# A change to a kernel

A Trainium2 kernel in Tile for eight cores. Each change is traced through the code before it is run; then its result is given, and at the end why.

## The inputs

From the reference program:

~~~python
D_MODEL = 1024
BATCH = 1
SEQ = 256
DEPTH = 4
N_MIXERS = 3
SB_HEADS = 16
SB_HEAD_DIM = D_MODEL // SB_HEADS
SB_BLOCK = 128
SSD_EXPAND = 2
SSD_D_INNER = SSD_EXPAND * D_MODEL
SSD_HEAD_DIM = 64
SSD_HEADS = SSD_D_INNER // SSD_HEAD_DIM
SSD_GROUPS = 8
SSD_HPG = SSD_HEADS // SSD_GROUPS
SSD_STATE = 128
SSD_CONV = 4
SSD_CHUNK = 128
SSD_CONV_DIM = SSD_D_INNER + 2 * SSD_GROUPS * SSD_STATE
SSD_IN_DIM = SSD_D_INNER + SSD_CONV_DIM + SSD_HEADS
SSD_NORM_GROUP = SSD_D_INNER // SSD_GROUPS
SC_WIDTH = 3
D_FF = 2816
RMS_EPS = 1e-6
N_SB_LAYERS = (DEPTH + 2) // 3
N_SSD_LAYERS = (DEPTH + 1) // 3
N_SC_LAYERS = DEPTH // 3
kernel_name = "hybrid_sb_ssd_shortconv_macaron"
_drawn_inputs = setup_float32
def setup_float32(seed: int = 0) -> dict:
    key = jax.random.key(0)
    ks = jax.random.split(key, 24)
    f32 = jnp.float32
    def wn(k, shape, fan_in):
        return jax.random.normal(k, shape, f32) * (fan_in ** -0.5)
    def gain(k, shape):
        return 1.0 + 0.01 * jax.random.normal(k, shape, f32)
    dt0 = jnp.exp(jax.random.uniform(ks[14], (N_SSD_LAYERS, SSD_HEADS), f32)
                  * (np.log(0.1) - np.log(0.001)) + np.log(0.001))
    dt_bias = dt0 + jnp.log(-jnp.expm1(-dt0))
    return {
        "x": jax.random.normal(ks[0], (BATCH, SEQ, D_MODEL), f32),
        "ffn1_norm": gain(ks[1], (DEPTH, D_MODEL)),
        "ffn1_w_gu": wn(ks[2], (DEPTH, D_MODEL, 2 * D_FF), D_MODEL),
        "ffn1_w_down": wn(ks[3], (DEPTH, D_FF, D_MODEL), D_FF),
        "mix_norm": gain(ks[4], (DEPTH, D_MODEL)),
        "ffn2_norm": gain(ks[5], (DEPTH, D_MODEL)),
        "ffn2_w_gu": wn(ks[6], (DEPTH, D_MODEL, 2 * D_FF), D_MODEL),
        "ffn2_w_down": wn(ks[7], (DEPTH, D_FF, D_MODEL), D_FF),
        "sb_w_qkv": wn(ks[8], (N_SB_LAYERS, D_MODEL, 3 * D_MODEL), D_MODEL),
        "sb_w_o": wn(ks[9], (N_SB_LAYERS, D_MODEL, D_MODEL), D_MODEL),
        "ssd_w_in": wn(ks[10], (N_SSD_LAYERS, D_MODEL, SSD_IN_DIM), D_MODEL),
        "ssd_conv_w": wn(ks[11], (N_SSD_LAYERS, SSD_CONV, SSD_CONV_DIM), SSD_CONV),
        "ssd_conv_b": 0.01 * jax.random.normal(ks[12], (N_SSD_LAYERS, SSD_CONV_DIM), f32),
        "ssd_dt_bias": dt_bias,
        "ssd_a_log": jnp.log(jax.random.uniform(ks[15], (N_SSD_LAYERS, SSD_HEADS), f32, 1.0, 16.0)),
        "ssd_d": gain(ks[16], (N_SSD_LAYERS, SSD_HEADS)),
        "ssd_norm": gain(ks[17], (N_SSD_LAYERS, SSD_D_INNER)),
        "ssd_w_out": wn(ks[18], (N_SSD_LAYERS, SSD_D_INNER, D_MODEL), SSD_D_INNER),
        "sc_w_in": wn(ks[19], (N_SC_LAYERS, D_MODEL, 3 * D_MODEL), D_MODEL),
        "sc_conv_w": wn(ks[20], (N_SC_LAYERS, SC_WIDTH, D_MODEL), SC_WIDTH),
        "sc_w_out": wn(ks[21], (N_SC_LAYERS, D_MODEL, D_MODEL), D_MODEL),
        "final_norm": gain(ks[22], (D_MODEL,)),
    }
def setup_float32(seed=0):
    import zlib
    import numpy as np
    out = dict(_drawn_inputs(seed))
    spreads = {}
    factors = {'ffn1_norm': 5.483,
     'mix_norm': 2.973,
     'ffn2_norm': 7.427,
     'ssd_conv_b': 26.811,
     'ssd_d': 64.0,
     'ssd_norm': 56.256,
     'final_norm': 31.819}
    for name, (base, spread) in spreads.items():
        noise = np.random.default_rng([zlib.crc32(name.encode()), seed]).standard_normal(out[name].shape)
        drawn = base * np.exp(spread * noise) if base else spread * noise
        out[name] = __import__('jax').numpy.asarray(drawn.astype(out[name].dtype))
    for name, factor in factors.items():
        out[name] = (out[name] * factor).astype(out[name].dtype)
    return out
def setup_inputs():
    return {k: jnp.asarray(v).astype(jnp.bfloat16) for k, v in setup_float32(0).items()}
~~~

## The kernel

This version passes the check below.

~~~python
import numpy as np
import ml_dtypes
import concourse.bass as bass
from concourse import mybir
ACT = mybir.ActivationFunctionType
OP = mybir.AluOpType
BF = mybir.dt.bfloat16
F32 = mybir.dt.float32
SH8 = ("core_a", "core_b", "hbm")
GROUPS = [list(range(8))]
EPS = 1e-6
NEG = -1.0e30
NSUB = 12
SILU, LNEXP = "silu_and_others", "natural_log_exp_and_others"
DEPTH = 4
def input_shard_spec():
    return {
        "ffn1_w_down": (None, SH8, None),
        "ffn2_w_down": (None, SH8, None),
        "sb_w_o": (None, SH8, None),
        "ssd_w_out": (None, SH8, None),
        "sc_w_out": (None, SH8, None),
    }
class Kern:
    def __init__(self, tc, ins, outs, stack):
        self.tc, self.nc, self.ins, self.out = tc, tc.nc, ins, outs[0]
        ent = stack.enter_context
        self.cst = ent(tc.tile_pool(name="cst", bufs=1))
        self.wp = ent(tc.tile_pool(name="wts", bufs=4))
        self.w1 = ent(tc.tile_pool(name="wts1", bufs=1))
        self.act = ent(tc.tile_pool(name="act", bufs=2))
        self.ps = ent(tc.tile_pool(name="psg", bufs=4, space=bass.MemoryType.PSUM))
        self.psd = ent(tc.tile_pool(name="psd", bufs=2, space=bass.MemoryType.PSUM))
        self.pss = ent(tc.tile_pool(name="pss", bufs=2, space=bass.MemoryType.PSUM))
        self.pid = self.nc.sync.partition_id()
        self.bulk = []
        self.hooks = {}
        self.idle = []
    def defer(self, name, fn):
        self.hooks.setdefault(name, []).append(fn)
    def hook(self, name):
        for fn in self.hooks.pop(name, []):
            fn()
    def load(self, out, in_):
        d = self.nc.sync.dma_start(out, in_)
        if len(self.bulk) >= DEPTH + 6:
            self.tc.add_manual_dep(
                d.ins,
                self.bulk[-DEPTH].ins.name,
                mybir.DependencyInfo(mybir.DependencyClass.Sync, mybir.DependencyReason.DATA),
                reason="few loads ahead of an exchange",
            )
        self.bulk.append(d)
    def const(self, name, arr, dt, eng=None):
        np_dt = ml_dtypes.bfloat16 if dt == BF else np.float32
        table = self.nc.inline_tensor(np.ascontiguousarray(arr.astype(np_dt)), name=name + "_tab")
        t = self.cst.tile(list(arr.shape), dt, name=name)
        (eng or self.nc.sync).dma_start(t[:], table[:])
        return t
    def bank(self, name):
        return self.ps.tile([128, 512], F32, name=name, tag="gu")
    def small(self, name):
        return self.pss.tile([128, 512], F32, name=name, tag="ss")
    def setup(self):
        nc, cst, ins, pid = self.nc, self.cst, self.ins, self.pid
        self.table(SILU)
        x = ins["x"]
        self.xtm = cst.tile([128, 2, 1024], BF, name="xtm")
        xown = cst.tile([128, 2, 128], BF, name="xown")
        grow = cst.tile([13, 128], BF, name="grow")
        grow0 = cst.tile([8, 128], BF, name="grow0")
        nc.scalar.dma_start(self.xtm[:, 0, :], x[0, 0:128, :])
        self.ident = self.const("ident", np.eye(128), BF, nc.scalar)
        self.identf = cst.tile([128, 128], F32, name="identf")
        nc.gpsimd.tensor_copy(self.identf[:], self.ident[:])
        nc.scalar.dma_start(grow0[:], ins["ffn1_norm"][0].rearrange("(k p) -> k p", p=128))
        w0 = self.load_ffn(1, 0)
        nc.scalar.dma_start(self.xtm[:, 1, :], x[0, 128:256, :])
        for n, key in enumerate(("ffn1_norm", "mix_norm", "ffn2_norm")):
            nc.sync.dma_start(grow[n * 4 : n * 4 + 4, :], ins[key][:, bass.ds(pid * 128, 128)])
        nc.sync.dma_start(grow[12:13, :], ins["final_norm"][bass.ds(pid * 128, 128)].unsqueeze(0))
        nc.sync.dma_start(
            xown[:], x[0].rearrange("(h t) f -> t h f", h=2)[:, :, bass.ds(pid * 128, 128)]
        )
        self.mhalf = cst.tile([128, 1], F32, name="mhalf")
        nc.vector.memset(self.mhalf[:], -0.5)
        self.ones_c = cst.tile([128, 1], BF, name="ones_c")
        nc.vector.memset(self.ones_c[:], 1.0 / 1024.0)
        self.ones_8 = cst.tile([8, 1], F32, name="ones_8")
        nc.vector.memset(self.ones_8[:], 1.0)
        self.ones_f = cst.tile([128, 128], F32, name="ones_f")
        nc.gpsimd.memset(self.ones_f[:], 1.0)
        self.ones_n = cst.tile([128, 128], BF, name="ones_n")
        nc.gpsimd.memset(self.ones_n[:], 1.0 / 256.0)
        self.ones_r = cst.tile([1, 128], BF, name="ones_r")
        nc.gpsimd.memset(self.ones_r[:], 1.0)
        self.eps = cst.tile([128, 1], F32, name="eps")
        nc.vector.memset(self.eps[:], EPS)
        self.ones_8f = cst.tile([8, 128], F32, name="ones_8f")
        nc.vector.memset(self.ones_8f[:], 1.0)
        self.q2 = [cst.tile([128, 2, 128], BF, name=f"q2_{h}") for h in range(2)]
        for h in range(2):
            nc.gpsimd.memset(self.q2[h][:], 0.0)
        self.raw = cst.tile([128, 4, 259], BF, name="raw")
        nc.gpsimd.memset(self.raw[:, :, 0:3], 0.0)
        self.chb = cst.tile([128, 258], F32, name="chb")
        nc.gpsimd.memset(self.chb[:, 0:2], 0.0)
        self.xg, self.recv, self.ssall = self.shared
        self.msg = [cst.tile([128, 8, 128], BF, name=f"msg{h}") for h in range(2)]
        self.xag = [cst.tile([128, 128], BF, name=f"xag{h}") for h in range(2)]
        self.ssrow = [cst.tile([1, 128], F32, name=f"ssrow{h}") for h in range(2)]
        self.xres = [cst.tile([128, 128], F32, name=f"xres{h}") for h in range(2)]
        self.xresg = [cst.tile([128, 128], F32, name=f"xresg{h}") for h in range(2)]
        self.ms0 = [None, None]
        p = self.pss.tile([128, 8], BF, name="pt_g0", tag="ss")
        nc.tensor.transpose(p[:], grow0[:], self.ident[0:8, 0:8])
        self.gain0 = cst.tile([128, 8], F32, name="gain0")
        nc.vector.tensor_copy(self.gain0[:], p[:])
        self.first_x(0)
        def own():
            p = self.pss.tile([128, 13], BF, name="pt_g", tag="ss")
            nc.tensor.transpose(p[:], grow[:], self.ident[0:13, 0:13])
            self.gown = cst.tile([128, 13], F32, name="gown")
            nc.vector.tensor_copy(self.gown[:], p[:])
            p = self.pss.tile([128, 2, 128], BF, name="pt_o", tag="ss")
            for h in range(2):
                nc.tensor.transpose(p[:, h, :], xown[:, h, :], self.ident[:])
            for h in range(2):
                nc.scalar.copy(self.xres[h][:], p[:, h, :])
                nc.vector.tensor_scalar(self.xresg[h][:], p[:, h, :], self.gcol(1), None, OP.mult)
        self.defer("G", lambda: (self.first_x(1), self.defer("G", own)))
        return w0
    def first_x(self, h):
        nc = self.nc
        p = self.ps.tile([128, 8, 128], BF, name="pt_x", tag="gu")
        for k in range(8):
            nc.tensor.transpose(p[:, k, :], self.xtm[:, h, k * 128 : (k + 1) * 128], self.ident[:])
        nc.vector.tensor_tensor(
            self.xg[h][:, 0:4, :], p[:, 0:4, :], self.gain0[:, 0:4].unsqueeze(2).to_broadcast([128, 4, 128]), OP.mult
        )
        nc.vector.tensor_tensor(
            self.xg[h][:, 4:8, :], p[:, 4:8, :], self.gain0[:, 4:8].unsqueeze(2).to_broadcast([128, 4, 128]), OP.mult
        )
        junk = self.act.tile([128, 1024], BF, name="junk", tag="junk", bufs=1)
        ms = self.act.tile([128, 1], F32, name="ms0", tag="ms0")
        nc.scalar.activation(junk[:], self.xtm[:, h, :], ACT.Square, accum_out=ms[:])
        self.ms0[h] = ms
    def gcol(self, s):
        col = 12 if s == NSUB else (s % 3) * 4 + s // 3
        return self.gown[:, col : col + 1]
    def load_late(self):
        nc, cst, ins, pid = self.nc, self.cst, self.ins, self.pid
        i = np.arange(128)
        self.ntri = self.const("ntri", -(i[:, None] > i[None, :]).astype(np.float32), BF)
        self.nones = self.const("nones", -np.ones((128, 128)), BF)
        neg = np.where(i[:, None] < i[None, :], 0.0, NEG)
        self.aneg = self.const("aneg", np.stack([neg] * 2, 1), BF)
    def load_ssd_params(self):
        nc, cst, ins, pid = self.nc, self.cst, self.ins, self.pid
        i = np.arange(128)
        self.triu = self.const("triu", (i[:, None] <= i[None, :]).astype(np.float32), F32)
        neg = np.where(i[:, None] <= i[None, :], 0.0, NEG)
        self.sneg = self.const("sneg", np.stack([neg] * 4, 1), BF)
        self.brow = cst.tile([1, 4, 128], BF, name="brow")
        r = self.srows = cst.tile([25, 128], BF, name="srows")
        cw = ins["ssd_conv_w"][0]
        cb = ins["ssd_conv_b"]
        nc.sync.dma_start(r[0:8, :], cw[:, bass.ds(pid * 256, 256)].rearrange("k (c p) -> k c p", c=2))
        nc.sync.dma_start(r[8:12, :], cw[:, bass.ds(2048 + pid * 128, 128)])
        nc.sync.dma_start(r[12:16, :], cw[:, bass.ds(3072 + pid * 128, 128)])
        nc.sync.dma_start(r[16:18, :], cb[0, bass.ds(pid * 256, 256)].rearrange("(c p) -> c p", c=2))
        nc.sync.dma_start(self.brow[:, 0:2, :], cb[:, bass.ds(pid * 256, 256)].rearrange("o (c p) -> o c p", c=2))
        nc.sync.dma_start(self.brow[:, 2, :], cb[:, bass.ds(2048 + pid * 128, 128)])
        nc.sync.dma_start(self.brow[:, 3, :], cb[:, bass.ds(3072 + pid * 128, 128)])
        nc.sync.dma_start(r[18:19, :], cb[:, bass.ds(2048 + pid * 128, 128)])
        nc.sync.dma_start(r[19:20, :], cb[:, bass.ds(3072 + pid * 128, 128)])
        nc.sync.dma_start(r[20:22, :], ins["ssd_norm"][0, bass.ds(pid * 256, 256)].rearrange("(c p) -> c p", c=2))
        nc.sync.dma_start(r[22:25, :], ins["sc_conv_w"][0, :, bass.ds(pid * 128, 128)])
        hr = self.hrow = cst.tile([1, 12], BF, name="hrow")
        for n, key in enumerate(("ssd_dt_bias", "ssd_a_log", "ssd_d")):
            nc.sync.dma_start(hr[:, n * 4 : n * 4 + 4], ins[key][:, bass.ds(pid * 4, 4)])
    def prep_ssd(self):
        nc, cst = self.nc, self.cst
        p = self.pss.tile([128, 25], BF, name="pt_s", tag="ss")
        nc.tensor.transpose(p[:], self.srows[:], self.ident[0:25, 0:25])
        self.sp = cst.tile([128, 25], F32, name="sparam")
        nc.vector.tensor_copy(self.sp[:], p[:])
        p = self.small("pt_h")
        nc.tensor.matmul(p[:, 0:12], self.ones_r[:], self.hrow[:], start=True, stop=True)
        self.hp = cst.tile([128, 12], F32, name="hparam")
        nc.vector.tensor_copy(self.hp[:], p[:, 0:12])
        self.nega = cst.tile([128, 4], F32, name="nega")
        nc.scalar.activation(self.nega[:], self.hp[:, 4:8], ACT.Exp)
        nc.vector.tensor_scalar(self.nega[:], self.nega[:], -1.0, None, OP.mult)
        self.dch = cst.tile([128, 2], F32, name="dch")
        for c in range(2):
            for e in range(2):
                nc.vector.tensor_copy(
                    self.dch[e * 64 : e * 64 + 64, c : c + 1],
                    self.hp[e * 64 : e * 64 + 64, 8 + 2 * c + e : 9 + 2 * c + e],
                )
        self.diag = cst.tile([128, 4, 4, 128], BF, name="diag")
        def one(c, k):
            col = (k * 2 + c) if c < 2 else (8 + (c - 2) * 4 + k)
            nc.gpsimd.tensor_scalar(
                self.diag[:, c, k, :], self.ident[:], self.sp[:, col : col + 1], None, OP.mult
            )
        self.dskip = cst.tile([128, 2, 128], BF, name="dskip")
        for c in range(2):
            nc.vector.tensor_scalar(self.dskip[:, c, :], self.ident[:], self.dch[:, c : c + 1], None, OP.mult)
        self.idle += [lambda c=c, k=k: one(c, k) for c in range(4) for k in range(4)]
    def load_ffn(self, which, layer):
        pid = self.pid
        gu = self.wp.tile([128, 8, 704], BF, name="wgu", tag="wgu")
        wd = self.wp.tile([128, 3, 1024], BF, name="wd", tag="wd")
        src = self.ins[f"ffn{which}_w_gu"][layer].rearrange("(k p) f -> p k f", p=128)
        for a in range(2):
            for kk in range(4):
                ks = slice(kk * 2, kk * 2 + 2)
                self.load(gu[:, ks, a * 352 : a * 352 + 352], src[:, ks, bass.ds(a * 2816 + pid * 352, 352)])
        sd = self.ins[f"ffn{which}_w_down"][layer]
        for m, n in ((0, 128), (1, 128), (2, 96)):
            self.load(wd[0:n, m, :], sd[m * 128 : m * 128 + n, :])
        return gu, wd
    def load_3(self, key, j, out_key):
        pid = self.pid
        w = self.w1.tile([128, 8, 384], BF, name="w3", tag="w3")
        src = self.ins[key][j].rearrange("(k p) f -> p k f", p=128)
        for n in range(3):
            for kk in range(2):
                ks = slice(kk * 4, kk * 4 + 4)
                self.load(w[:, ks, n * 128 : n * 128 + 128], src[:, ks, bass.ds(n * 1024 + pid * 128, 128)])
        wo = self.w1.tile([128, 1024], BF, name="wo", tag="wo")
        self.load(wo[:], self.ins[out_key][j])
        return w, wo
    def load_ssd(self):
        pid = self.pid
        w = self.w1.tile([128, 8, 772], BF, name="wssd")
        src = self.ins["ssd_w_in"][0].rearrange("(k p) f -> p k f", p=128)
        for dst, off, n in ((256, 2048, 256), (512, 4096, 128), (640, 5120, 128), (0, 0, 256)):
            for kk in range(2):
                ks = slice(kk * 4, kk * 4 + 4)
                self.load(w[:, ks, dst : dst + n], src[:, ks, bass.ds(off + pid * n, n)])
        self.load(w[:, :, 768:772], src[:, :, bass.ds(6144 + pid * 4, 4)])
        wo = self.w1.tile([128, 2, 1024], BF, name="wso")
        so = self.ins["ssd_w_out"][0].rearrange("(k p) f -> p k f", p=128)
        for k in range(2):
            self.load(wo[:, k, :], so[:, k, :])
        return w, wo
    def load_sub(self, s):
        layer, part = divmod(s, 3)
        if part != 1:
            return self.load_ffn(1 if part == 0 else 2, layer)
        if layer % 3 == 0:
            return self.load_3("sb_w_qkv", layer // 3, "sb_w_o")
        if layer % 3 == 1:
            return self.load_ssd()
        return self.load_3("sc_w_in", 0, "sc_w_out")
    def next_sem(self):
        s = self.cc.sems[self.sem_i]
        self.sem_i += 1
        return s
    def r_tok(self, h, p):
        nc = self.nc
        b = self.act.tile([128, 1], F32, name="rsq", tag="rsq")
        if self.ms0[h] is not None:
            nc.vector.tensor_scalar(b[:], self.ms0[h][:], 1.0 / 1024.0, EPS, OP.mult, OP.add)
            self.ms0[h] = None
        else:
            nc.tensor.matmul(p[:, 256:257], self.ssall[h][:], self.ones_8[:], start=True, stop=True)
            nc.vector.tensor_scalar(b[:], p[:, 256:257], EPS, None, OP.add)
        r = self.act.tile([128, 1], F32, name="rtok", tag="rtok", bufs=4)
        nc.gpsimd.tensor_tensor(r[:], b[:], self.mhalf[:], OP.pow)
        return r
    def r_both(self, h, p):
        nc = self.nc
        nc.tensor.matmul(p[:, 0:128], self.ones_8f[:], self.ssall[h][:], start=True, stop=True)
        nc.tensor.matmul(p[:, 128:129], self.ssall[h][:], self.ones_8[:], start=True, stop=True)
        return self.rsqrt(p[:, 0:129], 129, "rboth")
    def rsqrt(self, ms, n, tag):
        nc = self.nc
        r = self.act.tile([128, n], F32, name="rs", tag=tag)
        nc.scalar.activation(r[:], ms, ACT.Ln, bias=self.eps[:])
        nc.scalar.activation(r[:], r[:], ACT.Exp, scale=-0.5)
        return r
    def out_proj(self, h, s, parts, scale):
        nc = self.nc
        pd = [self.psd.tile([128, 4, 128], F32, name="pd", tag="pd") for _ in range(2)]
        n = len(parts)
        for i, (lhs, rhs, pre) in enumerate(parts):
            if pre is not None:
                pre()
            for f in range(8):
                nc.tensor.matmul(
                    pd[f // 4][:, f % 4, :],
                    lhs(f),
                    rhs,
                    start=i == 0 and f % 4 == 0,
                    stop=i == n - 1,
                    skip_group_check=True,
                )
        msg = self.msg[h]
        for b in range(2):
            nc.scalar.activation(msg[:, 4 * b : 4 * b + 2, :], pd[b][:, 0:2, :], ACT.Copy, scale=scale)
            nc.vector.tensor_scalar(msg[:, 4 * b + 2 : 4 * b + 4, :], pd[b][:, 2:4, :], scale, None, OP.mult)
        self.hook("S3")
        self.broadcast(self.recv[h], self.msg[h], rearrange="R p S f -> S p R f")
        keep = {}
        self.defer("S1", lambda: self.owner_sum(h, s, keep))
        self.defer("S2", lambda: self.owner_stats(h, s, keep))
    def broadcast(self, dst, src, **pattern):
        sem = self.next_sem()
        n = self.cc.remote_dma_broadcast_einops(dst[:], src[:], remote_sem=sem, **pattern)
        self.cc.wait_inc(sem, n, acquire=[dst[:]])
    def owner_sum(self, h, s, keep):
        nc = self.nc
        p = keep["p"] = self.small("psum")
        for k in range(8):
            nc.tensor.matmul(p[:, 0:128], self.ident[:], self.recv[h][:, k, :], start=k == 0, stop=k == 7)
        nc.vector.scalar_tensor_tensor(
            self.xag[h][:], p[:, 0:128], self.gcol(s + 1), self.xresg[h][:], OP.mult, OP.add
        )
        self.broadcast(self.xg[h], self.xag[h], repeat="R p f -> S p R f")
        def rest():
            nc.vector.tensor_tensor(self.xres[h][:], p[:, 0:128], self.xres[h][:], OP.add)
            sq = keep["sq"] = self.act.tile([128, 128], BF, name="sq", tag="sq")
            nc.scalar.activation(sq[:], self.xres[h][:], ACT.Square)
        self.defer("S1b", rest)
    def owner_stats(self, h, s, keep):
        self.hook("S1b")
        nc, p = self.nc, keep["p"]
        nc.tensor.matmul(p[0:1, 128:256], self.ones_c[:], keep["sq"][:], start=True, stop=True)
        nc.scalar.copy(self.ssrow[h][:], p[0:1, 128:256])
        self.broadcast(self.ssall[h], self.ssrow[h], repeat="R p f -> S (R p) f")
        if s + 2 <= NSUB:
            self.defer(
                "S3",
                lambda: nc.scalar.activation(self.xresg[h][:], self.xres[h][:], ACT.Copy, scale=self.gcol(s + 2)),
            )
    def proj(self, out, w, lo, n, h):
        for k in range(8):
            self.nc.tensor.matmul(out, w[:, k, lo : lo + n], self.xg[h][:, k, :], start=k == 0, stop=k == 7)
    def proj_tok(self, out, w, lo, n, h, mid=None):
        for k in range(8):
            if k == 4 and mid is not None:
                mid()
            self.nc.tensor.matmul(out, self.xg[h][:, k, :], w[:, k, lo : lo + n], start=k == 0, stop=k == 7)
    def rb(self, r, n):
        return r[:, 0:128].unsqueeze(1).to_broadcast([128, n, 128])
    def table(self, name):
        self.nc.scalar.preload_act_table_set(name)
    def ffn(self, h, s, w):
        nc = self.nc
        gu, wd = w
        sizes = (128, 128, 96)
        pg = self.bank("pgate")
        pr = self.small("pr")
        rs = []
        self.proj_tok(pg[:, 0:352], gu, 0, 352, h, lambda: rs.append(self.r_tok(h, pr)))
        r = rs[0]
        self.hook("G")
        pt = self.pss.tile([128, 3, 128], BF, name="pth", tag="ss")
        hs, ht, pu = [], [], []
        for m in range(3):
            hs.append(self.act.tile([128, 128], BF, name="hs", tag=f"hs{m}"))
            ht.append(self.act.tile([128, 128], BF, name="ht", tag=f"ht{m}"))
        def up(m):
            pu.append(self.bank("pup"))
            self.proj_tok(pu[m][:, 0 : sizes[m]], gu, 352 + m * 128, sizes[m], h)
        def mul(m):
            n = sizes[m]
            nc.vector.scalar_tensor_tensor(
                hs[m][:, 0:n], pu[m][:, 0:n], r[:], sg[:, m * 128 : m * 128 + n], OP.mult, OP.mult
            )
        def tr(m):
            n = sizes[m]
            nc.tensor.transpose(pt[0:n, m, :], hs[m][:, 0:n], self.ident[:])
            nc.scalar.copy(ht[m][0:n, :], pt[0:n, m, :])
        sg = self.act.tile([128, 352], F32, name="sg", tag="sg")
        nc.scalar.activation(sg[:], pg[:, 0:352], ACT.Silu, scale=r[:])
        up(0)
        mul(0)
        up(1)
        mul(1)
        self.hook("S1")
        tr(0)
        self.hook("S1b")
        up(2)
        mul(2)
        tr(1)
        pre = (None, lambda: (self.hook("S2"), tr(2)), None)
        parts = [
            (lambda f, m=m, n=n: wd[0:n, m, f * 128 : f * 128 + 128], ht[m][0:n, :], pre[m])
            for m, n in enumerate(sizes)
        ]
        self.out_proj(h, s, parts, 0.5)
        for fn in self.idle[:4]:
            fn()
        self.idle = self.idle[4:]
    def softplus(self, out, z, shape, tag):
        nc = self.nc
        a = self.act.tile(shape, F32, name="spa", tag=tag + "a")
        nc.scalar.activation(a[:], z, ACT.Abs)
        nc.scalar.activation(a[:], a[:], ACT.Exp, scale=-1.0)
        nc.scalar.activation(out, a[:], ACT.Ln, bias=1.0)
    def attention(self, h, s, w, st):
        nc = self.nc
        wqkv, wo = w
        if h == 0:
            self.table(LNEXP)
        p = self.bank("pqkv")
        pr = self.small("pr")
        rs = []
        def stats():
            nc.tensor.matmul(pr[:, 0:1], self.ssall[h][:], self.ones_8[:], start=True, stop=True)
            rs.append(self.rsqrt(pr[:, 0:1], 1, "ratt"))
        self.proj_tok(p[:, 0:384], wqkv, 0, 384, h, stats)
        r = rs[0]
        qk = self.act.tile([128, 256], BF, name="qk", tag="qk")
        v = self.act.tile([128, 128], BF, name="v", tag="v")
        nc.scalar.activation(qk[:], p[:, 0:256], ACT.Copy, scale=r[:])
        nc.vector.tensor_scalar(v[:], p[:, 256:384], r[:], None, OP.mult)
        yield
        if h == 0:
            self.hook("S1")
        pt = self.pss.tile([128, 2, 128], BF, name="ptq", tag="ss")
        for a in range(2):
            nc.tensor.transpose(pt[:, a, :], qk[:, a * 128 : a * 128 + 128], self.ident[:])
        q = self.q2[h]
        kt = self.act.tile([128, 128], BF, name="kt", tag="kt")
        for e in range(2):
            es = slice(e * 64, e * 64 + 64)
            nc.vector.tensor_scalar(q[es, e, :], pt[es, 0, :], 0.125, None, OP.mult)
        nc.scalar.copy(kt[:], pt[:, 1, :])
        st["k"].append(kt)
        st["v"].append(v)
        nb = h + 1
        n = 2 * nb
        pz = self.bank("pz").rearrange("p (b t) -> p b t", b=4)
        for kb in range(nb):
            o = pz[:, 2 * kb : 2 * kb + 2, :]
            nc.tensor.matmul(o, st["k"][kb][:], q[:], start=True, stop=kb < h)
            if kb == h:
                nc.tensor.matmul(o, self.ident[:], self.aneg[:], start=False, stop=True)
        if h == 0:
            self.hook("S2")
        l1 = self.act.tile([128, 4, 128], F32, name="l1", tag="l1")
        self.softplus(l1[:, 0:n, :], pz[:, 0:n, :], [128, n, 128], f"sp{n}")
        sp = self.act.tile([128, 4, 128], BF, name="spl", tag="spl")
        nc.vector.scalar_tensor_tensor(sp[:, 0:n, :], pz[:, 0:n, :], 0.0, l1[:, 0:n, :], OP.max, OP.add)
        lb = self.act.tile([128, 4, 128], F32, name="lb", tag="lb")
        nc.vector.scalar_tensor_tensor(lb[:, 0:n, :], pz[:, 0:n, :], 0.0, l1[:, 0:n, :], OP.min, OP.subtract)
        yield
        if h == 1:
            self.hook("S1")
        ptl = self.bank("ptl").rearrange("p (b t) -> p b t", b=4)
        for e in range(2):
            for kb in range(nb):
                o = ptl[:, kb * 2 + e, :]
                nc.tensor.matmul(o, self.ntri[:], sp[:, kb * 2 + e, :], start=True, stop=kb == h)
                if kb < h:
                    nc.tensor.matmul(o, self.nones[:], sp[:, 2 + e, :], start=False, stop=True)
        arg = self.act.tile([128, 4, 128], F32, name="arg", tag="arg")
        nc.vector.tensor_tensor(arg[:, 0:n, :], lb[:, 0:n, :], ptl[:, 0:n, :], OP.add)
        att = self.act.tile([128, 4, 128], BF, name="att", tag="att")
        nc.scalar.activation(att[:, 0:n, :], arg[:, 0:n, :], ACT.Exp)
        if h == 1 and s == 1:
            self.prep_ssd()
        if h == 1:
            self.table(SILU)
        yield
        po = self.bank("po")
        for e in range(2):
            for kb in range(nb):
                nc.tensor.matmul(
                    po[e * 64 : e * 64 + 64, 0:128],
                    st["v"][kb][:, e * 64 : e * 64 + 64],
                    att[:, kb * 2 + e, :],
                    start=kb == 0,
                    stop=kb == nb - 1,
                )
        if h == 1:
            self.hook("S2")
        ot = self.act.tile([128, 128], BF, name="ot", tag="ot")
        nc.vector.tensor_copy(ot[:], po[:, 0:128])
        self.out_proj(h, s, [(lambda f: wo[:, f * 128 : f * 128 + 128], ot[:], None)], 1.0)
        yield
    ATT_ORDER = (0, 0, 0, 1, 0, 1, 1, 1)
    def silu(self, out, v, tmp):
        nc = self.nc
        nc.scalar.activation(tmp, v, ACT.Exp, scale=-1.0)
        nc.scalar.activation(tmp, tmp, ACT.Ln, bias=1.0)
        nc.scalar.activation(tmp, tmp, ACT.Exp, scale=-1.0)
        nc.vector.tensor_tensor(out, v, tmp, OP.mult)
    def ssd(self, h, s, w, st):
        nc = self.nc
        win, wo = w
        t0 = 128 * h
        if h == 0:
            self.table(LNEXP)
        px = self.bank("px").rearrange("p (c t) -> p c t", c=4)
        pr = self.small("pr")
        for k in range(8):
            nc.tensor.matmul(pr[:, 264:268], self.xg[h][:, k, :], win[:, k, 768:772], start=k == 0, stop=k == 7)
        for c in (2, 3):
            self.proj(px[:, c, :], win, 256 + c * 128, 128, h)
        r = self.r_both(h, pr)
        for c in (0, 1):
            self.proj(px[:, c, :], win, 256 + c * 128, 128, h)
        dtr = self.act.tile([128, 4], F32, name="dtr", tag="dtr")
        nc.vector.scalar_tensor_tensor(dtr[:], pr[:, 264:268], r[:, 128:129], self.hp[:, 0:4], OP.mult, OP.add)
        tb = slice(3 + t0, 131 + t0)
        nc.vector.tensor_tensor(self.raw[:, 2:4, tb], px[:, 2:4, :], self.rb(r, 2), OP.mult)
        dl = self.act.tile([128, 4], F32, name="dl", tag="dl")
        self.softplus(dl[:], dtr[:], [128, 4], "spd")
        dt = self.act.tile([128, 4], F32, name="dt", tag="dt")
        nc.vector.scalar_tensor_tensor(dt[:], dtr[:], 0.0, dl[:], OP.max, OP.add)
        dta = self.act.tile([128, 4], F32, name="dta", tag="dta")
        nc.vector.tensor_tensor(dta[:], dt[:], self.nega[:], OP.mult)
        nc.vector.tensor_tensor(self.raw[:, 0:2, tb], px[:, 0:2, :], self.rb(r, 2), OP.mult)
        yield
        pc = self.bank("pc").rearrange("p (c t) -> p c t", c=4)
        xc = self.act.tile([128, 4, 128], BF, name="xc", tag="xc")
        ex = self.act.tile([128, 4, 128], F32, name="ex", tag="ex")
        def conv(cs):
            for c in cs:
                for k in range(4):
                    nc.tensor.matmul(
                        pc[:, c, :],
                        self.diag[:, c, k, :],
                        self.raw[:, c, t0 + k : t0 + k + 128],
                        start=k == 0,
                        stop=False,
                    )
                nc.tensor.matmul(pc[:, c, :], self.brow[:, c, :], self.ones_r[:], start=False, stop=True)
        pal = self.bank("pal").rearrange("p (c t) -> p c t", c=4)
        if h == 0:
            self.hook("S1")
        conv((2, 3))
        nc.tensor.matmul(pr[:, 272:276], self.triu[:], dta[:], start=True, stop=True)
        nc.tensor.matmul(pr[:, 276:280], self.ones_f[:], dta[:], start=True, stop=True)
        if h == 0:
            nc.tensor.matmul(pal[:], self.ident[:], self.sneg[:], start=True, stop=False, skip_group_check=True)
        for i in range(4):
            nc.tensor.matmul(
                pal[:, i, :],
                dta[:, i : i + 1].to_broadcast([128, 128]),
                self.triu[:],
                start=h == 1 and i == 0,
                stop=h == 0,
                skip_group_check=True,
            )
        ac = self.act.tile([128, 8], F32, name="ac", tag="ac")
        nc.vector.tensor_scalar(ac[:], pr[:, 272:280], -1.0, None, OP.mult)
        self.silu(xc[:, 2:4, :], pc[:, 2:4, :], ex[:, 2:4, :])
        if h == 1:
            ea = self.act.tile([128, 4, 128], F32, name="ea", tag="ea", bufs=1)
            nc.scalar.activation(ea[:], pal[:], ACT.Exp)
        conv((0, 1))
        if h == 1:
            nc.tensor.matmul(pal[:], self.ident[:], self.sneg[:], start=False, stop=True, skip_group_check=True)
        dec = self.act.tile([128, 4, 128], F32, name="dec", tag="dec")
        for i in range(4):
            nc.scalar.activation(dec[:, i, :], pal[:, i, :], ACT.Exp, bias=ac[:, i : i + 1])
        if h == 0:
            te = self.act.tile([128, 4], F32, name="te", tag="te")
            nc.vector.tensor_tensor(te[:], ac[:, 0:4], ac[:, 4:8], OP.subtract)
            nc.scalar.activation(te[:], te[:], ACT.Exp)
        self.silu(xc[:, 0:2, :], pc[:, 0:2, :], ex[:, 0:2, :])
        pz = self.bank("pzs")[:, 0:256].rearrange("p (c t) -> p c t", c=2)
        for c in range(2):
            self.proj(pz[:, c, :], win, c * 128, 128, h)
        zs = self.act.tile([128, 2, 128], F32, name="zs", tag="zs")
        zg = self.act.tile([128, 2, 128], F32, name="zg", tag="zg")
        if h == 0:
            self.hook("S2")
        yield
        pcb = self.bank("pcb")
        nc.tensor.matmul(pcb[:, 0:128], xc[:, 2, :], xc[:, 3, :], start=True, stop=True)
        nt = 3 if h == 0 else 2
        ptx = self.ps.tile([128, 3, 128], BF, name="ptx", tag="gu")
        for c in range(nt):
            nc.tensor.transpose(ptx[:, c, :], xc[:, c, :], self.ident[:])
        wt = self.act.tile([128, 4, 128], BF, name="wt", tag="wt")
        for c in range(2):
            nc.vector.tensor_tensor(
                wt[:, 2 * c : 2 * c + 2, :],
                dec[:, 2 * c : 2 * c + 2, :],
                pcb[:, 0:128].unsqueeze(1).to_broadcast([128, 2, 128]),
                OP.mult,
            )
        xd = self.act.tile([128, 4, 64], BF, name="xd", tag="xd")
        nc.vector.tensor_tensor(
            xd[:],
            ptx[:, 0:2, :].rearrange("p c (e d) -> p (c e) d", e=2),
            dt[:].unsqueeze(2).to_broadcast([128, 4, 64]),
            OP.mult,
        )
        if h == 1:
            ce = self.act.tile([128, 4, 128], BF, name="ce", tag="ce", bufs=1)
            nc.vector.tensor_tensor(ce[:], ea[:], xc[:, 3, :].unsqueeze(1).to_broadcast([128, 4, 128]), OP.mult)
        nc.vector.tensor_tensor(zs[:], pz[:], self.rb(r, 2), OP.mult)
        self.silu(zg[:], zs[:], ex[:, 0:2, :])
        py = self.bank("py")[:, 0:256].rearrange("p (c t) -> p c t", c=2)
        for c in range(2):
            nc.tensor.matmul(py[:, c, :], self.dskip[:, c, :], xc[:, c, :], start=True, stop=False, skip_group_check=True)
            for e in range(2):
                i = 2 * c + e
                o = py[e * 64 : e * 64 + 64, c, :]
                nc.tensor.matmul(o, xd[:, i, :], wt[:, i, :], start=False, stop=h == 0, skip_group_check=True)
                if h == 1:
                    nc.tensor.matmul(
                        o, st["s"][:, i * 64 : i * 64 + 64], ce[:, i, :], start=False, stop=True, skip_group_check=True
                    )
        y = self.act.tile([128, 2, 128], F32, name="y", tag="y")
        nc.vector.tensor_tensor(y[:], py[:], zg[:], OP.mult)
        ysq = self.act.tile([128, 2, 128], BF, name="ysq", tag="ysq")
        nc.scalar.activation(ysq[:], y[:], ACT.Square)
        if h == 1:
            self.hook("S1")
        yield
        pn = self.small("pn")
        for c in range(2):
            nc.tensor.matmul(pn[:, 0:128], self.ones_n[:], ysq[:, c, :], start=c == 0, stop=c == 1)
        rn = self.rsqrt(pn[:, 0:128], 128, "rn")
        if h == 0:
            bt = self.act.tile([128, 128], BF, name="bt", tag="bt", bufs=1)
            nc.scalar.copy(bt[:], ptx[:, 2, :])
        else:
            self.table(SILU)
        yn = self.act.tile([128, 2, 128], BF, name="yn", tag="yn")
        for c in range(2):
            nc.vector.scalar_tensor_tensor(yn[:, c, :], y[:, c, :], self.sp[:, 20 + c : 21 + c], rn[:], OP.mult, OP.mult)
        if h == 1:
            self.hook("S2")
        parts = [(lambda f, c=c: wo[:, c, f * 128 : f * 128 + 128], yn[:, c, :], None) for c in range(2)]
        self.out_proj(h, s, parts, 1.0)
        if h == 0:
            xte = self.act.tile([128, 4, 64], BF, name="xte", tag="xte", bufs=1)
            nc.vector.tensor_tensor(xte[:], xd[:], te[:].unsqueeze(2).to_broadcast([128, 4, 64]), OP.mult)
            pst = self.bank("pst")
            nc.tensor.matmul(pst[:, 0:256], bt[:], xte[:].rearrange("p a b -> p (a b)"), start=True, stop=True)
            st["s"] = self.act.tile([128, 256], BF, name="state", tag="state", bufs=1)
            nc.scalar.copy(st["s"][:], pst[:, 0:256])
        yield
    SSD_ORDER = (0, 0, 0, 1, 0, 1, 1, 1)
    def shortconv(self, h, s, w, st):
        nc = self.nc
        win, wo = w
        if h == 0:
            self.table(LNEXP)
        p = self.bank("psc")[:, 0:384].rearrange("p (c t) -> p c t", c=3)
        for c in range(3):
            self.proj(p[:, c, :], win, c * 128, 128, h)
        pr = self.small("pr")
        r = self.r_both(h, pr)
        self.hook("S1")
        t = self.act.tile([128, 3, 128], F32, name="tsc", tag="tsc")
        nc.vector.tensor_tensor(t[:], p[:], self.rb(r, 3), OP.mult)
        t0 = 128 * h
        nc.vector.tensor_tensor(self.chb[:, 2 + t0 : 130 + t0], t[:, 1, :], t[:, 2, :], OP.mult)
        u = self.act.tile([128, 128], F32, name="u", tag="u")
        nc.vector.tensor_scalar(u[:], self.chb[:, t0 : t0 + 128], self.sp[:, 22:23], None, OP.mult)
        for k in (1, 2):
            nc.vector.scalar_tensor_tensor(
                u[:], self.chb[:, t0 + k : t0 + k + 128], self.sp[:, 22 + k : 23 + k], u[:], OP.mult, OP.add
            )
        y = self.act.tile([128, 128], BF, name="ysc", tag="ysc")
        nc.vector.tensor_tensor(y[:], u[:], t[:, 0, :], OP.mult)
        self.hook("S2")
        if h == 1:
            self.table(SILU)
        self.out_proj(h, s, [(lambda f: wo[:, f * 128 : f * 128 + 128], y[:], None)], 1.0)
        yield
    SC_ORDER = (0, 1)
    def final_transpose(self, h):
        nc = self.nc
        pt = self.ps.tile([128, 1024], BF, name="ptf", tag="gu")
        for k in range(8):
            nc.tensor.transpose(pt[:, k * 128 : k * 128 + 128], self.xg[h][:, k, :], self.ident[:])
        return pt
    def final(self, h, pt):
        nc = self.nc
        r = self.r_tok(h, self.small("prf"))
        o = self.act.tile([128, 1024], BF, name="o", tag="o")
        nc.scalar.activation(o[:, 0:512], pt[:, 0:512], ACT.Copy, scale=r[:])
        nc.sync.dma_start(self.out[0, h * 128 : h * 128 + 128, 0:512], o[:, 0:512])
        nc.vector.tensor_scalar(o[:, 512:1024], pt[:, 512:1024], r[:], None, OP.mult)
        nc.sync.dma_start(self.out[0, h * 128 : h * 128 + 128, 512:1024], o[:, 512:1024])
    def run(self):
        w = {}
        w[0] = self.setup()
        plan = {0: [6], 1: [7], 2: [8], 3: [9], 5: [11], 7: [10]}
        w[1] = self.load_sub(1)
        self.load_late()
        w[2] = self.load_sub(2)
        w[3] = self.load_sub(3)
        self.load_ssd_params()
        w[4] = self.load_sub(4)
        w[5] = self.load_sub(5)
        for s in range(NSUB):
            layer, part = divmod(s, 3)
            if part != 1:
                for h in range(2):
                    self.ffn(h, s, w[s])
            else:
                fn, order = (
                    (self.attention, self.ATT_ORDER),
                    (self.ssd, self.SSD_ORDER),
                    (self.shortconv, self.SC_ORDER),
                )[layer % 3]
                st = {"k": [], "v": []}
                gens = [fn(h, s, w[s], st) for h in range(2)]
                for h in order:
                    next(gens[h])
            for n in plan.get(s, []):
                w[n] = self.load_sub(n)
        pt0 = self.final_transpose(0)
        self.hook("S1")
        self.hook("S2")
        self.final(0, pt0)
        self.final(1, self.final_transpose(1))
def kernel(tc, ins, outs):
    from contextlib import ExitStack
    eng = mybir.EngineType
    with ExitStack() as stack:
        k = Kern(tc, ins, outs, stack)
        shared_shapes = [([128, 8, 128], BF), ([128, 8, 128], BF), ([8, 128], F32)]
        bufs = [
            [k.cst.tile(shape, dt, name=f"sh{n}_{h}") for h in range(2)] for n, (shape, dt) in enumerate(shared_shapes)
        ]
        k.shared = bufs
        shared = [t[:] for pair in bufs for t in pair]
        with tc.collective(replica_groups=GROUPS, shared_outs=shared, sems=72) as cc:
            k.cc, k.sem_i = cc, 0
            with tc.manual_schedule(engines={eng.PE, eng.Activation, eng.DVE, eng.Pool, eng.SP}):
                k.run()
~~~

## The check

Each version is built for the chip and then run in the instruction-level simulator with its race detector on. The run must end, and the outputs must be finite and agree with the reference within bounds. A version can fail by a data race, a semaphore race, a deadlock, NaN or inf, wrong values, a read of memory that it has not written, or a refusal by the build. The simulator fills memory that was never written with NaN and refuses most reads of bytes that still belong to an earlier tile. Tile gives a tile its slot at its first write; tiles of one tag take their slots in the order in which the code first writes them, while other ready work may be reordered; a deadlock over slots is found when the kernel is built.

## Change 1, to the kernel above

~~~diff
--- before.py
+++ after.py
@@ -33,7 +33,7 @@
         self.psd = ent(tc.tile_pool(name="psd", bufs=2, space=bass.MemoryType.PSUM))
         self.pss = ent(tc.tile_pool(name="pss", bufs=2, space=bass.MemoryType.PSUM))
         self.pid = self.nc.sync.partition_id()
-        self.bulk = []
+        self.queue, self.issued, self.last = [], 0, {}
         self.hooks = {}
         self.idle = []
     def defer(self, name, fn):
@@ -42,20 +42,30 @@
         for fn in self.hooks.pop(name, []):
             fn()
     def load(self, out, in_):
-        d = self.nc.sync.dma_start(out, in_)
-        if len(self.bulk) >= DEPTH + 6:
-            self.tc.add_manual_dep(
-                d.ins,
-                self.bulk[-DEPTH].ins.name,
-                mybir.DependencyInfo(mybir.DependencyClass.Sync, mybir.DependencyReason.DATA),
-                reason="few loads ahead of an exchange",
-            )
-        self.bulk.append(d)
+        self.queue.append((out, in_))
+    def pump(self, n, after=None):
+        for out, in_ in self.queue[:n]:
+            d = self.nc.sync.dma_start(out, in_)
+            if after is not None:
+                self.tc.add_manual_dep(
+                    d.ins,
+                    after.ins.name,
+                    mybir.DependencyInfo(mybir.DependencyClass.Sync, mybir.DependencyReason.DATA),
+                    reason="exchanges go ahead of loads",
+                )
+                after = None
+        self.queue = self.queue[n:]
+        self.issued += n
+    def need(self, s):
+        self.pump(max(0, self.last[s] - self.issued))
     def const(self, name, arr, dt, eng=None):
         np_dt = ml_dtypes.bfloat16 if dt == BF else np.float32
         table = self.nc.inline_tensor(np.ascontiguousarray(arr.astype(np_dt)), name=name + "_tab")
         t = self.cst.tile(list(arr.shape), dt, name=name)
-        (eng or self.nc.sync).dma_start(t[:], table[:])
+        if eng is None:
+            self.load(t[:], table[:])
+        else:
+            eng.dma_start(t[:], table[:])
         return t
     def bank(self, name):
         return self.ps.tile([128, 512], F32, name=name, tag="gu")
@@ -74,7 +84,8 @@
         self.identf = cst.tile([128, 128], F32, name="identf")
         nc.gpsimd.tensor_copy(self.identf[:], self.ident[:])
         nc.scalar.dma_start(grow0[:], ins["ffn1_norm"][0].rearrange("(k p) -> k p", p=128))
-        w0 = self.load_ffn(1, 0)
+        w0 = self.load_sub(0)
+        self.pump(11)
         nc.scalar.dma_start(self.xtm[:, 1, :], x[0, 128:256, :])
         for n, key in enumerate(("ffn1_norm", "mix_norm", "ffn2_norm")):
             nc.sync.dma_start(grow[n * 4 : n * 4 + 4, :], ins[key][:, bass.ds(pid * 128, 128)])
@@ -165,20 +176,20 @@
         r = self.srows = cst.tile([25, 128], BF, name="srows")
         cw = ins["ssd_conv_w"][0]
         cb = ins["ssd_conv_b"]
-        nc.sync.dma_start(r[0:8, :], cw[:, bass.ds(pid * 256, 256)].rearrange("k (c p) -> k c p", c=2))
-        nc.sync.dma_start(r[8:12, :], cw[:, bass.ds(2048 + pid * 128, 128)])
-        nc.sync.dma_start(r[12:16, :], cw[:, bass.ds(3072 + pid * 128, 128)])
-        nc.sync.dma_start(r[16:18, :], cb[0, bass.ds(pid * 256, 256)].rearrange("(c p) -> c p", c=2))
-        nc.sync.dma_start(self.brow[:, 0:2, :], cb[:, bass.ds(pid * 256, 256)].rearrange("o (c p) -> o c p", c=2))
-        nc.sync.dma_start(self.brow[:, 2, :], cb[:, bass.ds(2048 + pid * 128, 128)])
-        nc.sync.dma_start(self.brow[:, 3, :], cb[:, bass.ds(3072 + pid * 128, 128)])
-        nc.sync.dma_start(r[18:19, :], cb[:, bass.ds(2048 + pid * 128, 128)])
-        nc.sync.dma_start(r[19:20, :], cb[:, bass.ds(3072 + pid * 128, 128)])
-        nc.sync.dma_start(r[20:22, :], ins["ssd_norm"][0, bass.ds(pid * 256, 256)].rearrange("(c p) -> c p", c=2))
-        nc.sync.dma_start(r[22:25, :], ins["sc_conv_w"][0, :, bass.ds(pid * 128, 128)])
+        self.load(r[0:8, :], cw[:, bass.ds(pid * 256, 256)].rearrange("k (c p) -> k c p", c=2))
+        self.load(r[8:12, :], cw[:, bass.ds(2048 + pid * 128, 128)])
+        self.load(r[12:16, :], cw[:, bass.ds(3072 + pid * 128, 128)])
+        self.load(r[16:18, :], cb[0, bass.ds(pid * 256, 256)].rearrange("(c p) -> c p", c=2))
+        self.load(self.brow[:, 0:2, :], cb[:, bass.ds(pid * 256, 256)].rearrange("o (c p) -> o c p", c=2))
+        self.load(self.brow[:, 2, :], cb[:, bass.ds(2048 + pid * 128, 128)])
+        self.load(self.brow[:, 3, :], cb[:, bass.ds(3072 + pid * 128, 128)])
+        self.load(r[18:19, :], cb[:, bass.ds(2048 + pid * 128, 128)])
+        self.load(r[19:20, :], cb[:, bass.ds(3072 + pid * 128, 128)])
+        self.load(r[20:22, :], ins["ssd_norm"][0, bass.ds(pid * 256, 256)].rearrange("(c p) -> c p", c=2))
+        self.load(r[22:25, :], ins["sc_conv_w"][0, :, bass.ds(pid * 128, 128)])
         hr = self.hrow = cst.tile([1, 12], BF, name="hrow")
         for n, key in enumerate(("ssd_dt_bias", "ssd_a_log", "ssd_d")):
-            nc.sync.dma_start(hr[:, n * 4 : n * 4 + 4], ins[key][:, bass.ds(pid * 4, 4)])
+            self.load(hr[:, n * 4 : n * 4 + 4], ins[key][:, bass.ds(pid * 4, 4)])
     def prep_ssd(self):
         nc, cst = self.nc, self.cst
         p = self.pss.tile([128, 25], BF, name="pt_s", tag="ss")
@@ -250,12 +261,15 @@
     def load_sub(self, s):
         layer, part = divmod(s, 3)
         if part != 1:
-            return self.load_ffn(1 if part == 0 else 2, layer)
-        if layer % 3 == 0:
-            return self.load_3("sb_w_qkv", layer // 3, "sb_w_o")
-        if layer % 3 == 1:
-            return self.load_ssd()
-        return self.load_3("sc_w_in", 0, "sc_w_out")
+            w = self.load_ffn(1 if part == 0 else 2, layer)
+        elif layer % 3 == 0:
+            w = self.load_3("sb_w_qkv", layer // 3, "sb_w_o")
+        elif layer % 3 == 1:
+            w = self.load_ssd()
+        else:
+            w = self.load_3("sc_w_in", 0, "sc_w_out")
+        self.last[s] = self.issued + len(self.queue)
+        return w
     def next_sem(self):
         s = self.cc.sems[self.sem_i]
         self.sem_i += 1
@@ -304,14 +318,16 @@
             nc.scalar.activation(msg[:, 4 * b : 4 * b + 2, :], pd[b][:, 0:2, :], ACT.Copy, scale=scale)
             nc.vector.tensor_scalar(msg[:, 4 * b + 2 : 4 * b + 4, :], pd[b][:, 2:4, :], scale, None, OP.mult)
         self.hook("S3")
-        self.broadcast(self.recv[h], self.msg[h], rearrange="R p S f -> S p R f")
+        self.broadcast(self.recv[h], self.msg[h], 2, rearrange="R p S f -> S p R f")
         keep = {}
         self.defer("S1", lambda: self.owner_sum(h, s, keep))
         self.defer("S2", lambda: self.owner_stats(h, s, keep))
-    def broadcast(self, dst, src, **pattern):
+    def broadcast(self, dst, src, loads, **pattern):
         sem = self.next_sem()
         n = self.cc.remote_dma_broadcast_einops(dst[:], src[:], remote_sem=sem, **pattern)
+        trig = self.cc.last_trigger
         self.cc.wait_inc(sem, n, acquire=[dst[:]])
+        self.pump(loads, trig)
     def owner_sum(self, h, s, keep):
         nc = self.nc
         p = keep["p"] = self.small("psum")
@@ -320,7 +336,7 @@
         nc.vector.scalar_tensor_tensor(
             self.xag[h][:], p[:, 0:128], self.gcol(s + 1), self.xresg[h][:], OP.mult, OP.add
         )
-        self.broadcast(self.xg[h], self.xag[h], repeat="R p f -> S p R f")
+        self.broadcast(self.xg[h], self.xag[h], 4, repeat="R p f -> S p R f")
         def rest():
             nc.vector.tensor_tensor(self.xres[h][:], p[:, 0:128], self.xres[h][:], OP.add)
             sq = keep["sq"] = self.act.tile([128, 128], BF, name="sq", tag="sq")
@@ -331,7 +347,7 @@
         nc, p = self.nc, keep["p"]
         nc.tensor.matmul(p[0:1, 128:256], self.ones_c[:], keep["sq"][:], start=True, stop=True)
         nc.scalar.copy(self.ssrow[h][:], p[0:1, 128:256])
-        self.broadcast(self.ssall[h], self.ssrow[h], repeat="R p f -> S (R p) f")
+        self.broadcast(self.ssall[h], self.ssrow[h], 0, repeat="R p f -> S (R p) f")
         if s + 2 <= NSUB:
             self.defer(
                 "S3",
@@ -691,8 +707,9 @@
         w = {}
         w[0] = self.setup()
         plan = {0: [6], 1: [7], 2: [8], 3: [9], 5: [11], 7: [10]}
+        self.load_late()
         w[1] = self.load_sub(1)
-        self.load_late()
+        self.pump(14)
         w[2] = self.load_sub(2)
         w[3] = self.load_sub(3)
         self.load_ssd_params()
@@ -700,6 +717,7 @@
         w[5] = self.load_sub(5)
         for s in range(NSUB):
             layer, part = divmod(s, 3)
+            self.need(s)
             if part != 1:
                 for h in range(2):
                     self.ffn(h, s, w[s])
~~~

### Trace

1. The diff, hunk by hunk.
 - `__init__`: `self.bulk` becomes `self.queue, self.issued, self.last`.
 - `load`: it only appends `(out, in_)`. The new `pump(n, after)` issues the first n queued DMAs on SP, with a Sync dependency on `after` for the first one. The new `need(s)` pumps up to `self.last[s]`.
 - `const`: tables without an engine go to the queue (`ntri`, `nones`, `aneg`, `triu`, `sneg`).
 - `setup`: `load_sub(0)` plus `pump(11)`.
 - `load_ssd_params`: `srows` (25x128), `brow` and `hrow` are filled by queued loads.
 - `load_sub`: it records `self.last[s]`.
 - `out_proj`, `broadcast`, `owner_sum`, `owner_stats`: broadcasts carry load counts 2, 4 and 0, pumped after `wait_inc`, tied to `self.cc.last_trigger`.
 - `run`: `load_late` moves before `load_sub(1)`, followed by `pump(14)`; `need(s)` opens each sub-layer.

2. Do the counts of the first pumps match the queue? `load_ffn` queues 2*4 = 8 gate/up loads and 3 down loads, 11 in all. `ident` passes `nc.scalar`, so it is issued at once. `pump(11)` therefore sends exactly w0; `issued` = 11 and `last[0]` = 11. The reads of w0 in `ffn` come later in program order, so this closes.

3. `pump(14)`: `load_late` queues 3 tables and `load_3` queues 3*2 + 1 = 7, so the queue holds 10, not 14. `self.queue[:14]` issues 10, and `self.issued += n` makes 25 where 21 were really issued. Does the surplus of 4 make a later `need` stop short? `last[1]` was 11 + 10 = 21, and all ten of its entries are out. `last[2]` is then formed as `self.issued + len(self.queue)` = 25 + 11 = 36, with the same surplus. At `need(2)` the difference `last[2] - issued` is still the number of its entries left. An overcount can arise only when a pump empties the queue, and then nothing recorded earlier is outstanding. The miscount is harmless.

4. The queue at the start of the s loop, in order: w2 11, w3 11, the SSD parameters, w4, w5. The parameters are `triu` and `sneg` (2), eleven `self.load` lines for `srows` and `brow`, and three for `hrow`: 16. w4 is 4*2 + 1 + 2 = 11, and w5 is 11. The sum is 60. In queue positions w2 is 1–11, w3 is 12–22, `triu` and `sneg` are 23–24, the `srows`/`brow` entries are 25–35, and `hrow` is 36–38.

5. Which line forces the SSD parameters out? They lie before w4, so `need(4)` covers them. But who reads them first? `prep_ssd` holds `nc.tensor.transpose(p[:], self.srows[:], ...)` and `nc.tensor.matmul(p[:, 0:12], self.ones_r[:], self.hrow[:], ...)`. It is called from `attention` under `if h == 1 and s == 1`, in sub-layer 1, three sub-layers before `need(4)`. At least 38 queued loads must thus be issued by that call for every row to have a writer in front of it. The pumps up to that point decide.

6. Pumps by hand in s = 0. `need(0)`: 11 - 25 is negative, so 0.
 - `ffn(0)`: `hook("S1")` has nothing deferred. `out_proj` broadcasts with 2, so 2 are issued.
 - `ffn(1)`: `hook("S1")` runs `owner_sum(0, 0)`, which broadcasts `xag` with 4, making 6. `hook("S2")` adds 0. `out_proj` adds 2, making 8.
 - The plan then appends w6 behind the 52 entries left.

7. Pumps in s = 1. `need(1)`: 21 - 33 is negative, so 0. `ATT_ORDER` is (0, 0, 0, 1, 0, 1, 1, 1).
 - Trip 1, h0 projections: none.
 - Trip 2, h0: `hook("S1")` runs `owner_sum(1, 0)`, 4, making 12; `hook("S2")` adds 0.
 - Trip 3, h0 `ptl` and `att`: none.
 - Trip 4, h1 projections: none.
 - Trip 5, h0 `out_proj`: 2, making 14.
 - Trip 6, h1 scores: none, since both hooks there are under `h == 0`.
 - Trip 7, h1: `hook("S1")` runs `owner_sum(0, 1)`, 4, making 18. The same trip then calls `self.prep_ssd()`.

8. So 18 loads have left the queue: w2 entirely and 7 of the 11 of w3. Positions 25 to 38 remain Python tuples; no DMA instruction writing `srows` or `hrow` has been emitted. Could another line write them? `srows` appears only as `r` in `load_ssd_params` and in the transpose; `hrow` only as `hr` and in the matmul. The `cst.tile(...)` calls write nothing. The reads thus precede every write in program order. A later pump cannot help, because a DMA traced after a read is ordered as a write after that read, not as its source.

9. Would reordering rescue it? `run` works inside `manual_schedule`, and in any case a dependency follows the traced order of accesses. Both operands are unwritten at the read on every schedule. The values would flow on into `self.sp`, `self.hp`, `nega`, `dch`, `diag` and `dskip`, with NaN from never-written SBUF, but the unwritten read is met first.

10. The remaining places.
 - `aneg`, `ntri` and `nones` precede w1 in the queue and went out with `pump(14)`, before attention.
 - `triu`, `sneg` and `brow` are first read in `ssd` at s = 4, after `need(4)`.
 - `grow` and `xown` still use direct `nc.sync.dma_start`.
 - The weight slots: `wp` has 4 buffers and w0, w2, w3, w5 fill them; w6 first writes behind w5 in the queue, after the reads of w0 were traced, so its slot wait meets finished work.
 - Each load tied to a trigger follows that trigger in the trace, which makes no backward edge on the printed lines. How `last_trigger` is set is left out.
 - DMA into SBUF from SP is a legal route for every queued entry, the same operands as before.

11. Weighing: the pump arithmetic holds for weights read under `need(s)`. `prep_ssd` runs at sub-layer 1 with 18 of the 38 necessary loads issued, so its transpose and matmul read `srows` and `hrow` that nothing has written. This is certain, not dependent on timing. The builder could conceivably object to a tile without a slot, but the fault itself is a read of never-written memory. The forecast is failure by that read.

Verdict before the run: it reads memory that it has not written, or goes out of bounds (chance of passing: 3 in 100).

### Result

The version produced NaN or inf.

~~~text
concourse.bass_interp.WorkerFailure: Worker process crashed during simulation: 3 (exit code 1), 4 (exit code 1), 6 (exit code 1), 7 (exit code 1), 8 (exit code 1)
Worker 3 raised bass_rust.NonfiniteError: pt_s_632 has 3200 nan elements, 100%
(The other workers' errors are in this exception's `raised`, and on stderr.)
~~~

## Why change 1 failed

Another version passed the same check. Against the failing version:

~~~diff
--- before.py
+++ after.py
@@ -201,8 +201,6 @@
         self.hp = cst.tile([128, 12], F32, name="hparam")
         nc.vector.tensor_copy(self.hp[:], p[:, 0:12])
         self.nega = cst.tile([128, 4], F32, name="nega")
-        nc.scalar.activation(self.nega[:], self.hp[:, 4:8], ACT.Exp)
-        nc.vector.tensor_scalar(self.nega[:], self.nega[:], -1.0, None, OP.mult)
         self.dch = cst.tile([128, 2], F32, name="dch")
         for c in range(2):
             for e in range(2):
@@ -480,8 +478,6 @@
         nc.vector.tensor_tensor(arg[:, 0:n, :], lb[:, 0:n, :], ptl[:, 0:n, :], OP.add)
         att = self.act.tile([128, 4, 128], BF, name="att", tag="att")
         nc.scalar.activation(att[:, 0:n, :], arg[:, 0:n, :], ACT.Exp)
-        if h == 1 and s == 1:
-            self.prep_ssd()
         if h == 1:
             self.table(SILU)
         yield
@@ -514,6 +510,8 @@
         t0 = 128 * h
         if h == 0:
             self.table(LNEXP)
+            nc.scalar.activation(self.nega[:], self.hp[:, 4:8], ACT.Exp)
+            nc.vector.tensor_scalar(self.nega[:], self.nega[:], -1.0, None, OP.mult)
         px = self.bank("px").rearrange("p (c t) -> p c t", c=4)
         pr = self.small("pr")
         for k in range(8):
@@ -710,14 +708,16 @@
         self.load_late()
         w[1] = self.load_sub(1)
         self.pump(14)
+        self.load_ssd_params()
         w[2] = self.load_sub(2)
         w[3] = self.load_sub(3)
-        self.load_ssd_params()
         w[4] = self.load_sub(4)
         w[5] = self.load_sub(5)
         for s in range(NSUB):
             layer, part = divmod(s, 3)
             self.need(s)
+            if s == 2:
+                self.prep_ssd()
             if part != 1:
                 for h in range(2):
                     self.ffn(h, s, w[s])
~~~

The rule, from the code: after change 1 `load` only appends to `self.queue`, and a DMA exists only once `pump` issues it. `load_ssd_params` is queued behind `w[2]` and `w[3]`, so the `srows` rows take positions from 25 on and `hrow` ends at 38. Nothing calls `need` for them before `prep_ssd` runs in sub-layer 1. By then the broadcasts have pumped 2 + 4 + 2 in sub-layer 0 and 4 + 2 + 4 in sub-layer 1, 18 in all.

So `nc.tensor.transpose(p[:], self.srows[:], ...)` reads a tile with no writer. SBUF starts as NaN, and all 128 x 25 = 3200 elements of `pt_s` are NaN, as the message counts. In the original kernel `nc.sync.dma_start` issued these rows before the loop.

The repair is a cure: `load_ssd_params` is queued before `w[2]`, the call in `attention` goes, and `prep_ssd` runs at `s == 2` after `need(2)`, whose target lies behind all 16 parameter loads.

On a chip this does harm: the transpose would take whatever bytes SBUF held, and `self.sp`, `self.hp`, `diag` and `dskip` are computed once from them and never again, so convolution taps, norm gains and head parameters would be wrong. This follows from the code and was not run.

The trace in hindsight. The forecast of failure and its cause were right, but the verdict named another form: it expected a refused read of unwritten memory, and the run reported NaN. Steps 6 and 7, with steps 4 and 5, decided it: 18 loads issued against 38 needed, and the recount gives the same 60 queued entries, 52 left after sub-layer 0 and 7 of 11 loads of `w[3]` out.

One step has false words. Step 9: "the unwritten read is met first". The message reports the NaN result, `pt_s_632 has 3200 nan elements`; the read itself was not refused. Step 11's "failure by that read" names the cause, not the form reported.

The result settles that later pumps do not rescue the transpose. The `hrow` read fails by the same arithmetic, though the message does not name it. Step 10 left `last_trigger` open; the passing version keeps that mechanism. No second fault was named.

To carry over. When direct loads become entries of a queue that is drained by counts, find the first reader of each queued tile, also one called from an earlier sub-layer than its main user. Then add up the loads really issued before that reader is traced.
